# A change to a kernel

A Trainium2 kernel in Tile. Each change is traced through the code before it is run; then its result is given, and at the end why.

## The reference

~~~python
import math
import jax, jax.numpy as jnp
from jax import lax
import numpy as np
D_MODEL = 1024
BATCH = 1
SEQ = 512
DEPTH = 1
CHUNK = 64
D_RNN = 1280
H_RNN = 16
RNN_BLOCK = D_RNN // H_RNN
CONV_A = 4
LRU_C = 8.0
H_ATT = 16
HEAD_DIM = 64
D_ATT = H_ATT * HEAD_DIM
Q_BLOCK = 128
D_FF = 3 * D_MODEL
CONV_F = 3
N_BRANCH = 2
D_IN = 2 * D_RNN + 3 * D_ATT + H_ATT + N_BRANCH * D_MODEL
RMS_EPS = 1e-6
kernel_name = "hybrid_rglru_forgetting_attn_convffn_block"
def rms_norm(x, gain):
    xf = x.astype(jnp.float32)
    y = xf * lax.rsqrt(jnp.mean(xf * xf, axis=-1, keepdims=True) + RMS_EPS)
    return (y * gain.astype(jnp.float32)).astype(x.dtype)
def causal_dwconv(x, w, b):
    k_w, c = w.shape
    y = lax.conv_general_dilated(
        x, w[:, None, :].astype(x.dtype), window_strides=(1,), padding=[(k_w - 1, 0)],
        dimension_numbers=("NWC", "WIO", "NWC"), feature_group_count=c)
    return y + b.astype(x.dtype)
def rg_lru(xc, w_a, b_a, w_x, b_x, lam):
    bsz, s, _ = xc.shape
    xb = xc.reshape(bsz, s, H_RNN, RNN_BLOCK)
    r = jax.nn.sigmoid(jnp.einsum("bshi,hij->bshj", xb, w_a).reshape(bsz, s, D_RNN) + b_a)
    i = jax.nn.sigmoid(jnp.einsum("bshi,hij->bshj", xb, w_x).reshape(bsz, s, D_RNN) + b_x)
    log_a = -LRU_C * r.astype(jnp.float32) * jax.nn.softplus(-lam.astype(jnp.float32))
    a = jnp.exp(log_a)
    b_term = jnp.sqrt(-jnp.expm1(2.0 * log_a)) * (i * xc).astype(jnp.float32)
    def combine(left, right):
        a1, h1 = left
        a2, h2 = right
        return a1 * a2, a2 * h1 + h2
    _, h = lax.associative_scan(combine, (a, b_term), axis=1)
    return h.astype(xc.dtype)
def forgetting_attention(q, k, v, f_logit):
    bsz, s, _ = q.shape
    q = q.reshape(bsz, s, H_ATT, HEAD_DIM).transpose(0, 2, 1, 3)
    k = k.reshape(bsz, s, H_ATT, HEAD_DIM).transpose(0, 2, 1, 3)
    v = v.reshape(bsz, s, H_ATT, HEAD_DIM).transpose(0, 2, 1, 3)
    cum = jnp.cumsum(jax.nn.log_sigmoid(f_logit.astype(jnp.float32)), axis=1).transpose(0, 2, 1)
    scale = 1.0 / math.sqrt(HEAD_DIM)
    outs = []
    for blk in range(s // Q_BLOCK):
        qs, qe = blk * Q_BLOCK, (blk + 1) * Q_BLOCK
        sc = jnp.einsum("bhqd,bhkd->bhqk", q[:, :, qs:qe], k[:, :, :qe]).astype(jnp.float32) * scale
        sc = sc + cum[:, :, qs:qe, None] - cum[:, :, None, :qe]
        allowed = jnp.arange(qe)[None, :] <= jnp.arange(qs, qe)[:, None]
        sc = jnp.where(allowed, sc, -jnp.inf)
        p = jax.nn.softmax(sc, axis=-1).astype(v.dtype)
        outs.append(jnp.einsum("bhqk,bhkd->bhqd", p, v[:, :, :qe]))
    o = jnp.concatenate(outs, axis=2)
    return o.transpose(0, 2, 1, 3).reshape(bsz, s, D_ATT)
def setup_inputs(seed: int = 0) -> dict:
    key = jax.random.key(seed)
    ks = jax.random.split(key, 24)
    f32 = jnp.float32
    nrm = lambda k, shape, fan_in: jax.random.normal(k, shape, f32) * (fan_in ** -0.5)
    gain = lambda k: 1.0 + 0.05 * jax.random.normal(k, (DEPTH, D_MODEL), f32)
    small = lambda k, shape: 0.01 * jax.random.normal(k, shape, f32)
    u = jax.random.uniform(ks[9], (DEPTH, D_RNN), f32, 0.9, 0.999)
    a0 = u ** (1.0 / LRU_C)
    lru_lambda = jnp.log(a0) - jnp.log1p(-a0)
    return {
        "x": jax.random.normal(ks[0], (BATCH, SEQ, D_MODEL), f32),
        "mix_norm_pre": gain(ks[1]),
        "mix_norm_post": gain(ks[2]),
        "w_in": nrm(ks[3], (DEPTH, D_MODEL, D_IN), D_MODEL),
        "conv_a_w": nrm(ks[4], (DEPTH, CONV_A, D_RNN), CONV_A),
        "conv_a_b": small(ks[5], (DEPTH, D_RNN)),
        "w_rg_a": nrm(ks[6], (DEPTH, H_RNN, RNN_BLOCK, RNN_BLOCK), RNN_BLOCK),
        "b_rg_a": small(ks[7], (DEPTH, D_RNN)),
        "w_rg_x": nrm(ks[8], (DEPTH, H_RNN, RNN_BLOCK, RNN_BLOCK), RNN_BLOCK),
        "b_rg_x": small(ks[10], (DEPTH, D_RNN)),
        "lru_lambda": lru_lambda,
        "b_forget": jax.random.uniform(ks[11], (DEPTH, H_ATT), f32, 1.0, 4.0),
        "b_merge": small(ks[12], (DEPTH, N_BRANCH, D_MODEL)),
        "w_proj_a": nrm(ks[13], (DEPTH, D_RNN, D_MODEL), D_RNN),
        "w_proj_b": nrm(ks[14], (DEPTH, D_ATT, D_MODEL), D_ATT),
        "w_out": nrm(ks[15], (DEPTH, D_MODEL, D_MODEL), D_MODEL),
        "ffn_norm_pre": gain(ks[16]),
        "ffn_norm_post": gain(ks[17]),
        "w_up": nrm(ks[18], (DEPTH, D_MODEL, 2 * D_FF), D_MODEL),
        "conv_f_w": nrm(ks[19], (DEPTH, CONV_F, 2 * D_FF), CONV_F),
        "conv_f_b": small(ks[20], (DEPTH, 2 * D_FF)),
        "w_down": nrm(ks[21], (DEPTH, D_FF, D_MODEL), D_FF),
    }
def reference(x, mix_norm_pre, mix_norm_post, w_in, conv_a_w, conv_a_b, w_rg_a, b_rg_a,
              w_rg_x, b_rg_x, lru_lambda, b_forget, b_merge, w_proj_a, w_proj_b, w_out,
              ffn_norm_pre, ffn_norm_post, w_up, conv_f_w, conv_f_b, w_down):
    offs = np.cumsum([D_RNN, D_RNN, D_ATT, D_ATT, D_ATT, H_ATT, D_MODEL]).tolist()
    for layer in range(DEPTH):
        h = rms_norm(x, mix_norm_pre[layer])
        proj = jnp.einsum("bsd,de->bse", h, w_in[layer])
        xa, ga, q, k, v, f_logit, g_a, g_b = jnp.split(proj, offs, axis=-1)
        xc = causal_dwconv(xa, conv_a_w[layer], conv_a_b[layer])
        hr = rg_lru(xc, w_rg_a[layer], b_rg_a[layer], w_rg_x[layer], b_rg_x[layer], lru_lambda[layer])
        y_a = jax.nn.gelu(ga) * hr
        y_b = forgetting_attention(q, k, v, f_logit + b_forget[layer])
        merged = (jax.nn.sigmoid(g_a + b_merge[layer, 0]) * jnp.einsum("bse,ed->bsd", y_a, w_proj_a[layer])
                  + jax.nn.sigmoid(g_b + b_merge[layer, 1]) * jnp.einsum("bse,ed->bsd", y_b, w_proj_b[layer]))
        mix_out = jnp.einsum("bsd,de->bse", merged, w_out[layer])
        x = x + rms_norm(mix_out, mix_norm_post[layer])
        h = rms_norm(x, ffn_norm_pre[layer])
        up = jnp.einsum("bsd,df->bsf", h, w_up[layer])
        up = causal_dwconv(up, conv_f_w[layer], conv_f_b[layer])
        gate, val = jnp.split(up, 2, axis=-1)
        ffn_out = jnp.einsum("bsf,fd->bsd", jax.nn.gelu(gate) * val, w_down[layer])
        x = x + rms_norm(ffn_out, ffn_norm_post[layer])
    return x
_drawn_inputs = setup_inputs
def setup_inputs(seed=0):
    import zlib
    import numpy as np
    out = dict(_drawn_inputs(seed))
    spreads = {}
    factors = {'b_rg_a': 40.017, 'b_rg_x': 24.726, 'b_merge': 8.0, 'conv_f_b': 6.921}
    for name, (base, spread) in spreads.items():
        noise = np.random.default_rng([zlib.crc32(name.encode()), seed]).standard_normal(out[name].shape)
        drawn = base * np.exp(spread * noise) if base else spread * noise
        out[name] = __import__('jax').numpy.asarray(drawn.astype(out[name].dtype))
    for name, factor in factors.items():
        out[name] = (out[name] * factor).astype(out[name].dtype)
    return out
~~~

## The kernel

This version passes the check below. Parts that the changes do not touch are left out, as marked.

~~~python
from contextlib import ExitStack
import concourse.bass as bass
import concourse.tile as tile
from concourse import mybir
from concourse.masks import make_identity
from concourse._compat import with_exitstack
F32 = mybir.dt.float32
F32R = mybir.dt.float32r
BF16 = mybir.dt.bfloat16
AF = mybir.ActivationFunctionType
ALU = mybir.AluOpType
AX = mybir.AxisListType
PSUM = bass.MemoryType.PSUM
P = 128
S = 512
D = 1024
KD = D // P
NT = S // P
DR = 1280
TR = DR // P
# ... lines 21 to 23 left out
H = 16
# ... lines 25 to 27 left out
B_XA, B_GA, B_Q, B_K, B_MA, B_MB, B_V = 0, 10, 20, 28, 36, 44, 52
O_XA, O_GA, O_Q, O_K, O_V, O_F, O_MA, O_MB = 0, 1280, 2560, 3584, 4608, 5632, 5648, 6672
C_CAW, C_CAB, C_BA, C_BX, C_LAM = 0, 40, 50, 60, 70
C_CFW, C_CFB, C_MA, C_MB, C_BF = 80, 224, 272, 280, 288
NC = 289
# ... lines 33 to 43 left out
PO = [0, 128, 384, 768, 1280]
# ... lines 45 to 47 left out
HT = 64
def turns(ap, d=HT):
    if ap.shape[-1] == 2 * d:
        return ap.rearrange("p (a i) -> p i a", a=2)
    return ap.rearrange("p (t a i) -> p t i a", a=2, i=d)
def parted(ap, d=HT):
    if ap.shape[-1] == 2 * d:
        return ap.rearrange("p (i a) -> p a i", a=2)
    return ap.rearrange("p (t i a) -> p t a i", a=2, i=d)
# ... lines 57 to 60 left out
def placed(ap, d=HT):
    if ap.shape[-1] == 2 * d:
        return ap.rearrange("p (a i) -> p a i", a=2)
    return ap.rearrange("p (t a i) -> p t a i", a=2, i=d)
# ... lines 65 to 82 left out
):
    nc = tc.nc
    act, dve, pool, pe = nc.scalar, nc.vector, nc.gpsimd, nc.tensor
    cpool = ctx.enter_context(tc.tile_pool(name="consts", bufs=1))
    wpool = ctx.enter_context(tc.tile_pool(name="weights", bufs=4))
    pstk = ctx.enter_context(ExitStack())
    pspools = [pstk.enter_context(tc.tile_pool(name="psum", bufs=8, space=PSUM, reuse_waits="tile"))]
    small = ctx.enter_context(tc.tile_pool(name="small", bufs=4))
    def bank(name):
        return pspools[-1].tile([P, 512], F32, tag="ps", name=name)
# ... lines 93 to 101 left out
    cpt = cpool.tile([P, NC], F32, name="cpt")
# ... lines 103 to 160 left out
    def rows(w, k):
        return w[k * P : (k + 1) * P, :], (D,)
    order = [(f"xa{t}", *cols(w_in, B_XA + t)) for t in range(TR)]
# ... lines 164 to 234 left out
    def log1p_exp_neg(z, tl):
        y = tl("y")
        dve.scalar_tensor_tensor(out=y, in0=z, scalar=-1.0, in1=z, op0=ALU.mult, op1=ALU.max)
        act.activation(out=y, in_=y, func=AF.Exp, scale=-1.0)
        d = tl("d")
        dve.tensor_scalar(out=d, in0=y, scalar1=2.0, scalar2=None, op0=ALU.add)
        dve.reciprocal(d, d)
        s = tl("s")
        dve.tensor_tensor(out=s, in0=y, in1=d, op=ALU.mult)
        dve.tensor_tensor(out=d, in0=s, in1=s, op=ALU.mult)
        dve.tensor_scalar(out=y, in0=d, scalar1=1.0 / 17.0, scalar2=None, op0=ALU.mult)
        for c in (15, 13, 11, 9, 7, 5, 3):
            dve.scalar_tensor_tensor(out=y, in0=y, scalar=1.0 / c, in1=d, op0=ALU.add, op1=ALU.mult)
        dve.scalar_tensor_tensor(out=s, in0=y, scalar=1.0, in1=s, op0=ALU.add, op1=ALU.mult)
        return s
    mstk = ExitStack()
    gstk = ExitStack()
    hpool = mstk.enter_context(tc.tile_pool(name="hT", bufs=1))
    hh = hpool.tile([P, KD, S], F32R, name="hh")
    hl = hpool.tile([P, KD, S], F32R, name="hl")
    vpools = [mstk.enter_context(tc.tile_pool(name="vy0", bufs=4, reuse_waits="tile"))]
# ... lines 256 to 280 left out
    KH, SH = KD // 2, S // 2
    def sub(out, a, b):
        dve.tensor_tensor(out=out, in0=a, in1=b, op=ALU.subtract)
# ... lines 284 to 292 left out
    class Pair:
# ... lines 294 to 351 left out
        def sums_lo(self, i):
            tl = wpool.tile([P, D], F32R, tag="wl", name=self.name(f"tl{i}"))
# ... lines 354 to 428 left out
    with ExitStack() as rg:
        rt, ixt, tt = {}, {}, {}
        last_act = [None]
        with ExitStack() as r0:
            xpool = r0.enter_context(tc.tile_pool(name="xc", bufs=6, reuse_waits="tile"))
            gwpool = r0.enter_context(tc.tile_pool(name="rgw", bufs=2, reuse_waits="tile"))
# ... lines 435 to 450 left out
            def gate_prep(t):
# ... lines 452 to 461 left out
                tl = None
# ... lines 463 to 466 left out
                else:
                    tl = gwpool.tile([P, S], F32R, tag="halo_l", name=f"halo_l{t}", bufs=1)
# ... lines 469 to 475 left out
            def gate_mm(t):
                n = HROWS[t]
                gh, gl, th, tl = gw.pop(t)
# ... lines 479 to 494 left out
            with tc.tile_pool(name="pre", bufs=2, side="right", reuse_waits="tile") as pre, ExitStack() as wp:
                wpre = wp.enter_context(tc.tile_pool(name="wpre", bufs=2, side="right", reuse_waits="tile"))
# ... lines 497 to 517 left out
                ones = xpool.tile([P, S], F32R, tag="xc", name="ones")
# ... lines 519 to 537 left out
                def scaled(t, g):
                    c = HALVES[g]
                    dve.scalar_tensor_tensor(out=xns[t][:, c], in0=xts[t][:, c], scalar=rss[t], in1=pgain[g],
                                             op0=ALU.mult, op1=ALU.mult)
                def turn(t, g):
                    ptr[t, g] = turn_block(xns[t], t, g, "p")
                def evac_hi(t, g):
                    lasts[0] = turned_hi(ptr[t, g], t, g, hh)
                def evac_lo(t, g):
                    lasts[1] = turned_lo(ptr[t, g], t, g, hh, hl)
                def half(i, c):
                    project_half(pss[i], us[i].parts(), hh, hl, c)
                def by_kind(i, c, kinds):
                    wh, wl = us[i].parts()
                    for n, (w, h, k0, k1) in enumerate(kinds):
                        for k in range(k0, k1):
                            pe.matmul(pss[i][:, c], (wh, wl)[w][:, k], turns((hh, hl)[h][:, k, c]),
# ... lines 555 to 563 left out
                for c in HALVES:
                    pool.tensor_tensor(out=us[0].wl[:, c], in0=us[0].raw[:, c], in1=us[0].wh[:, c].bitcast(F32),
                                       op=ALU.subtract)
# ... lines 567 to 598 left out
                for t in (2, 3):
                    project(pss[t], us[t].parts(), hh, hl)
                man.close()
                for i in lasts:
                    after.enter_context(tc.issue_after(i.ins))
                lm = pre.tile([P, TR], F32, name="lm", bufs=1)
                lam = cpt[:, C_LAM : C_LAM + TR]
                l1p = log1p_exp_neg(lam, lambda n: pre.tile([P, TR], F32, name=f"lp_{n}_sp", bufs=1))
                dve.tensor_scalar(out=lm, in0=lam, scalar1=-1.0, scalar2=0.0, op0=ALU.mult, op1=ALU.max)
                dve.scalar_tensor_tensor(out=lm, in0=l1p, scalar=2.0, in1=lm, op0=ALU.mult, op1=ALU.add)
                dve.tensor_scalar(out=sp4, in0=lm, scalar1=4.0, scalar2=None, op0=ALU.mult)
                dve.tensor_scalar(out=sp8, in0=lm, scalar1=-8.0, scalar2=None, op0=ALU.mult)
                dve.tensor_scalar(out=hb, in0=cpt[:, C_MA : C_MA + 2 * KD], scalar1=0.5, scalar2=None, op0=ALU.mult)
# ... lines 612 to 621 left out
            rpool = rg.enter_context(tc.tile_pool(name="rgate", bufs=TR, side="right", reuse_waits="tile"))
            for t in range(NF, TR + NF):
                u = unit(order[t][0])
                if t - 3 < TR:
                    gate_prep(t - 3)
                if t < TR:
                    ps = bank(f"xa{t}")
                    project(ps, u, hh, hl)
# ... lines 630 to 637 left out
                if t < TR:
                    conv_a(t, ps)
                    next(ga)
                    split_a(t)
                else:
                    next(ga)
                next(ga, None)
        after.close()
        vpools.append(mstk.enter_context(tc.tile_pool(name="vy1", bufs=4, reuse_waits="tile")))
        rg2 = rg.enter_context(ExitStack())
        tpool = rg2.enter_context(tc.tile_pool(name="rtanh", bufs=TR, side="right", reuse_waits="tile"))
        gpool = rg2.enter_context(tc.tile_pool(name="gelu", bufs=2, side="right", reuse_waits="tile"))
        def batch(ops):
            with tc.issue_after(last_act[0].ins):
                for op in ops:
                    last_act[0] = op()
        def rg_tanh(t):
            tt[t] = tpool.tile([P, S], F32, tag="tt", name=f"tt{t}")
            return lambda: act.activation(out=tt[t], in_=rt[t], func=AF.Tanh, scale=sp4[:, t : t + 1])
        def rg_exp(t):
            return lambda: act.activation(out=rt[t], in_=rt[t], func=AF.Exp, scale=sp8[:, t : t + 1])
        def rg_sqrt(t):
            return lambda: act.activation(out=tt[t], in_=tt[t], func=AF.Sqrt)
        def inflow(t):
            dve.scalar_tensor_tensor(out=ixt[t], in0=rt[t], scalar=1.0, in1=ixt[t], op0=ALU.add, op1=ALU.mult)
        def scan(t):
            dve.tensor_tensor(out=tt[t], in0=tt[t], in1=ixt[t], op=ALU.mult)
            dve.tensor_tensor_scan(out=ixt[t], data0=rt[t], data1=tt[t], initial=0.0, op0=ALU.mult, op1=ALU.add)
        gas, yh, yl = {}, {}, {}
        def gate_out(t):
            gl = gpool.tile([P, S], F32, tag="gelu", name=f"gelu{t}")
            batch([lambda: act.activation(out=gl, in_=gas[t], func=AF.Gelu_apprx_tanh)])
            dve.tensor_tensor(out=gl, in0=gl, in1=ixt[t], op=ALU.mult)
            yh[t] = rpool.tile([P, S], F32R, tag="r", name=f"yh{t}")
            yl[t] = rpool.tile([P, S], F32R, tag="ix", name=f"yl{t}")
# ... lines 673 to 688 stand in the diff
            gas[t] = bank(f"ga{t}")
            w = unit(f"ga{t}")
            project(gas[t], w, hh, hl)
            background(2, w)
            sq, sc = steps.get(t, ((), ()))
            batch([rg_sqrt(i) for i in sq])
            for i in sc:
                scan(i)
            for i in outs.get(t, ()):
# ... lines 698 to 732 stand in the diff
        gates = Halved("g", lambda e: w_in[(B_MA if e[:2] == "ma" else B_MB) + int(e[2])], hh, hl)
        GP = [(f"{w}{e}", f"{w}{e + 1}") for w in ("ma", "mb") for e in range(0, 8, 2)]
        gp = {}
        dstk = mstk.enter_context(ExitStack())
# ... lines 737 to 762 stand in the diff
                gp[0].sums_hi(0)
                gp[0].sums_lo(0)
            elif step == 15:
                gp[0].sums_hi(1)
                gp[0].sums_lo(1)
        pps = {}
        for step, (e, half) in enumerate(PA_ORDER):
            if half == 0:
                pps[e] = bank(f"pa{e}")
            wh, wl = unit(f"pa{e}_{half}", min(2, len(PA_ORDER) - step))
            for i in range(5):
                k = 5 * half + i
                mm3(pps[e], wh[:, i], wl[:, i], turns(yh[k], SH), turns(yl[k], SH), k == 0, k == TR - 1)
            background(1, (wh, wl))
            if half == 1:
                act.copy(pa[:, e], pps[e])
            early_sums(step)
# ... lines 780 to 784 left out
    def gate_use(name, tg):
        e = int(name[2])
        if name[:2] == "ma":
            dve.scalar_tensor_tensor(out=pa[:, e], in0=tg, scalar=1.0, in1=pa[:, e], op0=ALU.add, op1=ALU.mult)
        else:
            nc.sync.dma_start(gmb[e], tg)
    def held(name, ahead):
        ps = bank(name)
        project(ps, unit(name, ahead), hh, hl)
        return ps
    def gate_epilogue(b, which, step):
        if b and step < 2:
            name = b.tiles[which == "c"]
            if step == 0:
# ... lines 799 to 802 left out
    def prep_alloc(p):
        bias = []
        for h in (2 * p, 2 * p + 1):
            B = bpool.tile([P, PO[NT]], F32, tag="B", name=f"B{h}")
            nc.gpsimd.dma_start(B, cnd[h : h + 1, :].partition_broadcast(P))
            bias.append(B)
        for B in bias:
            for b in (3, 2, 1, 0):
                diag = B[:, PO[b + 1] - P : PO[b + 1]]
# ... lines 812 to 814 left out
    with ExitStack() as g2:
        spool = g2.enter_context(tc.tile_pool(name="gsums", bufs=1, side="right", reuse_waits="tile"))
        gates.sh = [spool.tile([P, KH, SH], F32R, name=f"gsh{i}") for i in range(4)]
        gates.sl = [spool.tile([P, KH, SH], F32R, name=f"gsl{i}") for i in range(4)]
        gp[1] = Pair(gates, 1, GP[1])
        man = g2.enter_context(ExitStack())
        man.enter_context(tc.manual_schedule())
        for i, f in enumerate((fq[3], fq[0], fq[2], fq[1])):
            act.copy(gates.sh[i], f)
            sub(gates.sl[i], f, gates.sh[i].bitcast(F32))
        hfstk.close()
        st0pool = splitstk.enter_context(tc.tile_pool(name="gsplit0", bufs=2, side="right", reuse_waits="tile"))
        st1pool = splitstk.enter_context(tc.tile_pool(name="gsplit1", bufs=2, side="right", reuse_waits="tile"))
        gates.stpools = [st0pool, st1pool]
        gates.subtract = True
        none = Nothing()
        p, n = gp[0], gp[1]
# ... lines 832 to 846 left out
        gp[2] = Pair(gates, 2, GP[2])
        def more(j):
            if j + 3 < len(GP):
                gp[j + 3] = Pair(gates, j + 3, GP[j + 3])
            elif j + 2 < len(GP):
                pass
            elif j + 2 == len(GP):
                fetch(where["q1"])
        for j in range(len(GP)):
            period(gp[j], gp.get(j - 1), gp.get(j + 1, none), gp.get(j + 2, none), gate_epilogue, lambda: more(j))
            gp.pop(j - 1, None)
        splitstk.close()
        sumstk.close()
        bpool = bstk.enter_context(tc.tile_pool(name="bias", bufs=2, reuse_waits="tile"))
        bias = prep_alloc(0)
        b = gp.pop(len(GP) - 1)
# ... lines 863 to 867 left out
    with ExitStack() as at:
        at.enter_context(bstk)
        apool = at.enter_context(tc.tile_pool(name="attn", bufs=2, reuse_waits="tile"))
        def halves(ps, name):
            hi = apool.tile([P, S], F32R, tag=f"{name[0]}h", name=f"h_{name}", bufs=1)
            lo = apool.tile([P, S], F32R, tag=f"{name[0]}l", name=f"l_{name}", bufs=1)
            rounded.append(act.copy(by_fours(hi), fours(ps)))
            dve.tensor_tensor(out=by_fours(lo), in0=fours(ps), in1=by_fours(hi.bitcast(F32)), op=ALU.subtract)
            return hi, lo
        def scores(p, q, k, bias):
            regs = []
            for h in (2 * p, 2 * p + 1):
                b02, b1, b3 = bank(f"s{h}a"), bank(f"s{h}b"), bank(f"s{h}c")
                regs.append([b02[:, 0:128], b1[:, 0:256], b02[:, 128:512], b3])
            for b in (3, 2, 1, 0):
                w = P * (b + 1)
                for i, (l, r) in enumerate(((0, 0), (0, 1), (1, 0))):
                    for j in range(2):
                        c = slice(HD * j, HD * (j + 1))
                        pe.matmul(regs[j][b], q[l][c, b * P : w], turns(k[r][c, 0:w]), start=i == 0, stop=i == 2)
            res = []
            for j in range(2):
                h = 2 * p + j
                Pt = apool.tile([P, PO[NT]], F32, tag="P", name=f"P{h}", bufs=4)
                mx = small.tile([P, NT], F32, tag="mx", name=f"mx{h}")
                sm = small.tile([P, NT], F32, tag="sm", name=f"sm{h}")
# ... lines 894 to 902 left out
                res.append((Pt, sm))
            return res
        def normalise(pts):
            for Pt, sm in pts:
                dve.reciprocal(sm, sm)
                for b in (3, 2, 0, 1):
                    w = P * (b + 1)
                    dve.tensor_scalar(out=Pt[:, PO[b] : PO[b] + w], in0=Pt[:, PO[b] : PO[b] + w],
                                      scalar1=sm[:, b : b + 1], scalar2=None, op0=ALU.mult)
        def pt(p, pts):
            blocks = [PO[b] + kb * P for kb in (0, 1, 3, 2) for b in range(kb, NT)]
            tbs = [[bank(f"pt{2 * p + j}_{half}") for half in range(2)] for j in range(2)]
            rest = [bank(f"pt{2 * p}_r{half}") for half in range(2)]
# ... lines 916 to 922 left out
            for j in range(2):
                h = 2 * p + j
                th = apool.tile([P, PO[NT]], F32R, tag="PTh", name=f"PTh{h}")
                tl = apool.tile([P, PO[NT]], F32R, tag="PTl", name=f"PTl{h}")
                thv, tlv = (a.rearrange("p (i h c) -> p i h c", h=2, c=HD) for a in (th, tl))
                for i0, i1, src, o in ((0, 8, tbs[j], 0), (8, 10, rest, P * j)):
                    for half in range(2):
                        ps = src[half][:, o : o + (i1 - i0) * HD].rearrange("p (i c) -> p i c", c=HD)
                        copied[p] = act.copy(thv[:, i0:i1, half], ps)
                        dve.tensor_tensor(out=tlv[:, i0:i1, half], in0=ps, in1=thv[:, i0:i1, half].bitcast(F32), op=ALU.subtract)
                res.append((th, tl))
            return res
        def av(p, pts):
            y = apool.tile([P, S], F32, tag="y", name=f"y{p}", bufs=2)
            tmp = apool.tile([P, S], F32, tag="ytmp", name=f"ytmp{p}", bufs=1)
            for j in range(2):
                th, tl = pts[j]
                po = bank(f"av{2 * p + j}")
                for kb in range(NT):
                    st = vt[p][:, kb, 2 * j : 2 * j + 2, :].rearrange("p a b -> p (a b)")
                    d = slice(PTO[kb], PTO[kb] + S - kb * P)
                    pe.matmul(po[:, kb * P :], st, turns(th[:, d]), start=kb == 0, stop=False)
                    pe.matmul(po[:, kb * P :], st, turns(tl[:, d]), start=False, stop=kb == NT - 1)
                r = slice(HD * j, HD * (j + 1))
                o = slice(HD * (1 - j), HD * (2 - j))
                act.copy(tmp[r], po[o])
                dve.tensor_tensor(out=y[r], in0=po[r], in1=tmp[r], op=ALU.add)
            yb[p] = vpools[p // 4].tile([P, 2, S], F32R, tag="vy", name=f"yb{p}")
            act.copy(yb[p][:, 0], y)
            dve.tensor_tensor(out=yb[p][:, 1], in0=y, in1=yb[p][:, 0].bitcast(F32), op=ALU.subtract)
        pb, pbw = {}, {}
        def pb_part(e, ks):
            if e not in pb:
                pb[e] = bank(f"pb{e}")
                with ExitStack() as held_back:
                    if e == 2:
                        held_back.enter_context(tc.issue_after(copied[KD - 2].ins))
                    pbw[e] = unit(f"pb{e}", 1)
            wh, wl = pbw[e]
            for k in ks:
                mm3(pb[e], wh[:, k], wl[:, k], turns(yb[k][:, 0]), turns(yb[k][:, 1]), k == 0, k == KD - 1)
        rounded, copied = [], {}
        def behind(name, ahead=2):
            with tc.issue_after(rounded[-1].ins):
# ... lines 967 to 969 left out
        for p in range(KD):
# ... lines 971 to 975 left out
            if 0 < p < KD - 1:
                pq = bank(f"q{p + 1}")
                project(pq, (unit if p > 1 else behind)(f"q{p + 1}"), hh, hl)
            elif p:
# ... lines 980 to 982 left out
            if p < KD - 1:
                pk = bank(f"k{p + 1}")
                project(pk, behind(f"k{p + 1}", 2 if p else 0), hh, hl)
# ... lines 986 to 1000 left out
        for e in range(2):
            for w in pbw[e]:
                pe.matmul(pb[e], w[:, i], turns(yb[i][:, 0]), start=False, stop=False)
        for e in range(2):
            pe.matmul(pb[e], pbw[e][0][:, i], turns(yb[i][:, 1]), start=False, stop=False)
        pb_part(2, range(KD - 1))
        av(KD - 1, pts)
    ustk = ExitStack()
    h2pool = ustk.enter_context(tc.tile_pool(name="h2T", bufs=1, side="right", reuse_waits="tile"))
    h2h = h2pool.tile([P, KD, S], F32R, name="h2h")
    h2l = h2pool.tile([P, KD, S], F32R, name="h2l")
    mgpool = gstk.enter_context(tc.tile_pool(name="merged", bufs=1, side="right", reuse_waits="tile"))
# ... lines 1013 to 1019 left out
    dstk.close()
    for e in range(2):
        tg_load(e)
    for e in range(KD):
        tg_load(e + 2)
        pb_part(e, range(KD - 1 if e < 3 else 0, KD))
        tg = tgs[e]
        dve.scalar_tensor_tensor(out=tg, in0=tg, scalar=1.0, in1=pb[e], op0=ALU.add, op1=ALU.mult)
        pool.tensor_tensor(out=tg, in0=tg, in1=pa[:, e], op=ALU.add)
        act.copy(placed(mh[:, e]), parted(tg))
        dve.tensor_tensor(out=placed(ml[:, e]), in0=parted(tg), in1=placed(mh[:, e].bitcast(F32)), op=ALU.subtract)
    mstk.close()
    fstk = ctx.enter_context(ExitStack())
# ... lines 1033 to 1038 stand in the diff
            for hf in halves:
                c = slice(512 * hf, 512 * hf + 512)
                dst = acc[t][hf]
                pe.matmul(dst, ah[:, tok], turns(wh[:, c], SH), start=k == 0, stop=False)
                pe.matmul(dst, ah[:, tok], turns(wl[:, c], SH), start=False, stop=False)
                pe.matmul(dst, al[:, tok], turns(wh[:, c], SH), start=False, stop=k == nk - 1)
    ups = Halved("", lambda e: w_up[int(e[2:])], h2h, h2l)
    def up_pair(j):
        return Pair(ups, j, (f"up{j}", f"up{j + JF}"))
    turned, scaled2 = {}, {}
    with ExitStack() as mix:
        wfpools = [mix.enter_context(tc.tile_pool(name="wfirst0", bufs=1, reuse_waits="tile"))]
        wfpools.append(mix.enter_context(tc.tile_pool(name="wfirst1", bufs=1, reuse_waits="tile")))
        npool = mix.enter_context(tc.tile_pool(name="norm", bufs=2, reuse_waits="tile"))
        special["up0"], special[f"up{JF}"] = wfpools
        hf = npool.tile([P, KD, S], F32, name="hf", bufs=1)
        gb = [npool.tile([P, D], F32, name=f"gain{i}", bufs=1) for i in range(2)]
        nstk = ExitStack()
        n2pool = nstk.enter_context(tc.tile_pool(name="norm2", bufs=2, reuse_waits="tile"))
        for i in range(2):
            nc.sync.dma_start(gb[i], gains[i + 1 : i + 2, :].partition_broadcast(P))
        def mix_norm(t, acc):
            u = n2pool.tile([P, D], F32, tag="u", name=f"u{t}")
            xn = n2pool.tile([P, D], F32, tag="xn", name=f"xn2_{t}")
            s2 = small.tile([P, 2], F32, tag="s2", name=f"s2_mix{t}")
            for i, c in enumerate(HALVES):
                act.activation(out=xn[:, c], in_=acc[t][i], func=AF.Square, accum_out=s2[:, i : i + 1])
                dve.tensor_tensor(out=u[:, c], in0=acc[t][i], in1=gb[0][:, c], op=ALU.mult)
            yield
            ss = small.tile([P, 1], F32, tag="ss", name=f"ss_mix{t}")
            dve.tensor_tensor(out=ss, in0=s2[:, 0:1], in1=s2[:, 1:2], op=ALU.add)
            rs = rstd_of(ss, f"mix{t}", eps4)
            if t > 1:
                yield
            s3 = small.tile([P, 2], F32, tag="s2", name=f"s2_f{t}")
            for i, c in enumerate(HALVES):
# ... lines 1075 to 1080 stand in the diff
            rs = rstd_of(ss, f"f{t}")
            for c in HALVES:
                scaled2[t] = dve.scalar_tensor_tensor(out=xn[:, c], in0=x2t[:, t, c], scalar=rs, in1=gb[1][:, c],
                                                      op0=ALU.mult, op1=ALU.mult)
            yield
            turned[t] = to_channels(xn, t, h2h, h2l, hf, "f")
        def out_phase(ph, acc, steps):
            late = []
            for k in range(KD):
# ... lines 1090 to 1092 left out
                else:
                    late.append((k, mh[:, k], ml[:, k], wh, wl))
                for g in steps.get(k, ()):
                    next(g, None)
# ... lines 1097 to 1099 left out
        acc = [{t: [bank(f"wo{t}_{i}") for i in range(2)] for t in (0, 1)}]
        out_phase(0, acc[0], {})
        acc.append({t: [bank(f"wo{t}_{i}") for i in range(2)] for t in (2, 3)})
        g0, g1 = mix_norm(0, acc[0]), mix_norm(1, acc[0])
        next(g0)
        next(g1)
        out_phase(1, acc[1], {0: (g0, g1), 1: (g0, g1), 3: (g0,), 4: (g1,)})
        gstk.close()
        spool = ustk.enter_context(tc.tile_pool(name="sums", bufs=1, side="right", reuse_waits="tile"))
# ... lines 1109 to 1111 left out
        ups.tpool = ustk.enter_context(tc.tile_pool(name="tsum", bufs=3, side="right", reuse_waits="tile"))
        def token_sums(t):
# ... lines 1114 to 1117 left out
            dve.tensor_tensor(out=f21, in0=f11, in1=f21, op=ALU.subtract)
            dve.tensor_tensor(out=f11, in0=f22, in1=f11, op=ALU.subtract)
            dve.tensor_tensor(out=f12, in0=f12, in1=f11, op=ALU.subtract)
            yield
            for i, f in enumerate((f22, f11, f21, f12)):
                act.copy(sh[i][:, :, c1], f)
                dve.tensor_tensor(out=sl[i][:, :, c1], in0=f, in1=sh[i][:, :, c1].bitcast(F32), op=ALU.subtract)
        first = []
        def first_half(e, ready_only=False):
            first.append((bank(f"up{e}"), unit(f"up{e}", 0)))
            project_half(*first[-1], h2h, h2l, X)
        g2, g3 = mix_norm(2, acc[1]), mix_norm(3, acc[1])
        next(g2)
        next(g3)
# ... lines 1132 to 1134 left out
        for _ in range(2):
            next(g2)
            next(g3)
        first_half(1)
        next(g2)
        fetch(where[f"up{1 + JF}"], scaled2[2])
        next(g3)
        next(g2, None)
        fetch(where["up2"])
        first_half(1 + JF)
        next(g3, None)
# ... lines 1146 to 1149 left out
        next(s2)
        first_half(2 + JF)
        nstk.close()
        st1pool = ustk.enter_context(tc.tile_pool(name="strassen1", bufs=2, side="right", reuse_waits="tile"))
        ups.stpools = [ustk.enter_context(tc.tile_pool(name="strassen", bufs=2, side="right", reuse_waits="tile")), st1pool]
        with ExitStack() as later:
            for i in turned[NT - 1]:
                later.enter_context(tc.issue_after(i.ins))
# ... lines 1158 to 1161 left out
        with tc.manual_schedule():
            next(s2, None)
# ... lines 1164 to 1166 left out
            next(s3)
# ... lines 1168 to 1171 left out
            next(s3, None)
    ypool = fstk.enter_context(tc.tile_pool(name="ff", bufs=3, reuse_waits="tile"))
    ydram = ctx.enter_context(tc.tile_pool(name="ffd", bufs=1, space=bass.MemoryType.DRAM))
    yd = [ydram.tile([P, 2, S], F32, name=f"yd{j}") for j in range(JF // 2)]
    upool = ustk.enter_context(tc.tile_pool(name="up", bufs=3, reuse_waits="tile"))
# ... lines 1177 to 1181 left out
    def taps(e, ps, c):
        for j in (1, 0):
            s = 2 - j
            dve.scalar_tensor_tensor(out=c[:, s:], in0=ps[:, : S - s], scalar=col(C_CFW + 3 * e + j),
                                     in1=c[:, s:], op0=ALU.mult, op1=ALU.add)
    def gelu(g):
        last_act[0] = act.activation(out=g, in_=g, func=AF.Gelu_apprx_tanh)
    def glu(j, g, v):
        y = ypool.tile([P, S], F32, tag="yf", name=f"yf{j}", bufs=2)
        (dve if j == JF - 1 else pool).tensor_tensor(out=y, in0=g, in1=v, op=ALU.mult)
        (nc.gpsimd if j == JF - 1 else nc.sync).dma_start(yd[j // 2][:, j % 2], y)
    def up_epilogue(b, which, step):
        if which == "a" and step > 1 and not b:
            if step == 3:
# ... lines 1196 to 1198 left out
        elif b and step == 0:
# ... lines 1200 to 1202 left out
        elif b and step == 1:
            e, ps = (b.j, b.a) if which == "a" else (b.j + JF, b.c)
            taps(e, ps, b.u[which])
        elif b and step == 2:
            gelu(b.u["a"])
        elif b:
# ... lines 1209 to 1218 left out
    man2 = ExitStack()
# ... lines 1220 to 1248 left out
    m.sums(0)
    PRODUCTS = (1, 4, 5, 6, 7, 3, 2)
    WQ = {1: (0, 0), 2: (1, 0), 3: (1, 1), 4: 3, 5: 0, 6: 1, 7: 2}
    STEPS = [(n, m) for n in PRODUCTS for m in range(NS)]
    wd, yraw, yhl, dpools, LATE = {}, {}, {}, [], 4
    def load_w(i):
        if i < len(STEPS):
            n, m = STEPS[i]
            wd[i] = Split(td[WQ[n]][m] if n > 3 else down_block(*WQ[n], m), (2, DH), f"dn{n}_{m}")
# ... lines 1258 to 1272 stand in the diff
            y_hi(i)
            wd[i].lo(dve)
            y_lo(i)
    slot, kept = {}, {}
    def down_step(i, ts=(0, 1), c=None):
        n, m = STEPS[i]
        fresh = n in (1, 2, 4, 5)
        if m == 0 and fresh and ts[0] == 0:
            slot[n] = [bank(f"dn{n}_{t}") for t in range(2)]
            if n == 2:
                slot[n][1] = [slot[n][1], bank("dn2_2")]
        dst = slot[{6: 1, 7: 1, 3: 5}.get(n, n)]
        wh, wl = wd[i].parts()
        ah, al = yhl[i][:2]
        for t in ts:
# ... lines 1288 to 1291 left out
            for d, x in outs:
                h = slice(x.start // 2, x.stop // 2)
                for k in range(2):
                    first, last = fresh and m == k == 0, m == NS - 1 and k == 1
                    bh, bl = turns(wh[:, k], SH)[:, h], turns(wl[:, k], SH)[:, h]
# ... lines 1297 to 1300 left out
    def load(j):
        if NU < j < JF - 3:
            pairs[j + 3] = up_pair(j + 3)
        elif j == JF - 2:
# ... lines 1305 to 1307 left out
    with man2:
# ... lines 1309 to 1358 left out
        ustk.close()
        dpool = fstk.enter_context(tc.tile_pool(name="down", bufs=1, reuse_waits="tile"))
        dpools.append(dpool)
# ... lines 1362 to 1365 left out
        def minus(out, a, b):
            dve.scalar_tensor_tensor(out=out, in0=a, scalar=-1.0, in1=b, op0=ALU.mult, op1=ALU.subtract)
# ... lines 1368 to 1371 left out
        def s1(m):
            sub(q[1, 0, m], q[1, 1, m], q[1, 0, m])
# ... lines 1374 to 1383 left out
        def hold(i, ps):
            kept[i] = [dpool.tile([P, DH], F32, name=f"kept{i}_{t}") for t in range(2)]
            for t in range(2):
                act.copy(kept[i][t], ps[t])
        def fold(i, t, ps):
            dve.tensor_tensor(out=kept[i][t], in0=ps, in1=kept[i][t], op=ALU.add)
        s2o = {t: small.tile([P, 3], F32, name=f"s2_o{t}", bufs=1) for t in range(NT)}
        os = [dpool.tile([P, D], F32, name=f"o{t}") for t in range(NT)]
# ... lines 1392 to 1394 left out
        def gained(t, h, src):
            dve.tensor_tensor(out=os[t][:, HALVES[h]], in0=src, in1=gpost[:, HALVES[h]], op=ALU.mult)
        rso = {}
        def scale_of(t, third=None):
            ss = small.tile([P, 1], F32, tag="ss", name=f"ss_o{t}")
            dve.tensor_scalar(out=ss, in0=s2o[t][:, 0:1], scalar1=s2o[t][:, 1:2], scalar2=third, op0=ALU.add,
                              **({} if third is None else {"op1": ALU.add}))
            rso[t] = rstd_of(ss, f"o{t}")
        def finish(t, c, queue):
            dve.scalar_tensor_tensor(out=os[t][:, c], in0=os[t][:, c], scalar=rso[t], in1=x2t[:, t, c],
                                     op0=ALU.mult, op1=ALU.add)
# ... lines 1406 to 1412 stand in the diff
        gpost = dpool.tile([P, D], F32, name="gpost")
        for m in range(3):
            load_22(m)
        load_w(7)
        for m in range(NS):
            for i, f, a in ((1, load_22, (m,)), (6, load_q, (1, 0, m)), (12, load_q, (0, 0, m)), (19, load_12, (m,)),
                            (8, s1, (m,)), (14, s2, (m,)), (20, s3, (m,)), (26, s4, (m,))):
                if f is not load_22 or m > 2:
                    extra[i + m].append(lambda f=f, a=a: f(*a))
# ... lines 1422 to 1427 stand in the diff
        extra[at_[7] - 1].append(lambda: hold(6, slot[1]))
        for t in range(2):
            todo = []
            for h, n in ((1, 5), (0, 4)):
                todo += [lambda t=t, n=n: fold(n, t, slot[1][t]),
                         lambda t=t, h=h, n=n: (square(2 + t, h, kept[n][t]), gained(2 + t, h, kept[n][t]))]
            todo.append(lambda t=t: (scale_of(2 + t), finish_by_dma(2 + t, (nc.gpsimd, nc.sync)[t])))
            for i, f in enumerate(todo):
                extra[at_[3] + 4 * t + i].append(f)
        for t in range(2):
            a = at_[2] + 2 + t
            extra[a].append(lambda t=t: fold(6, t, slot[5][t]))
            extra[a].append(lambda t=t: (square(t, 1, kept[6][t]), gained(t, 1, kept[6][t])))
        for i in range(3, len(STEPS)):
# ... lines 1442 to 1444 left out
            if i < len(STEPS) - LATE:
                prep(i + 2)
                for f in extra[i]:
# ... lines 1448 to 1450 left out
        for i in range(len(STEPS) - LATE, len(STEPS)):
            for f in extra[i]:
# ... lines 1453 to 1462 left out
        def gained_part(t, c):
            dve.tensor_tensor(out=os[t][:, c], in0=kept[1][t][:, c], in1=gpost[:, c], op=ALU.mult)
# ... lines 1465 to 1477 left out
_INS = ["x", "gains", "cp", "w_in", "w_f", "rgw", "w_proj_a", "w_proj_b", "w_out", "w_up", "w_down"]
_OUTS = [((S, D), "float32")]
def _lay_out(ins):
    import numpy as np
    f = lambda n: np.asarray(ins[n])[0]
    cp = np.zeros((P, NC), np.float32)
    tiles = lambda v: v.reshape(-1, P).T
    cp[:, C_CAW:C_CAB] = f("conv_a_w").T.reshape(TR, P, 4).transpose(1, 0, 2).reshape(P, -1)
# ... lines 1486 to 1489 left out
    cp[:, C_CFW:C_CFB] = f("conv_f_w").T.reshape(2 * JF, P, 3).transpose(1, 0, 2).reshape(P, -1)
    cp[:, C_CFB:C_MA] = tiles(f("conv_f_b"))
    cp[:, C_MA:C_MB] = tiles(f("b_merge")[0])
    cp[:, C_MB:C_BF] = tiles(f("b_merge")[1])
    cp[:H, C_BF] = f("b_forget")
    rg = np.zeros((P, TR, 4, P), np.float32)
    for g, name in enumerate(("w_rg_a", "w_rg_x")):
        w = f(name)
        def block_rows(r0, r1, t, dst):
            for b in range(H):
# ... lines 1500 to 1512 left out
    def spread(w):
        return w.reshape(w.shape[0], -1, HB, 2).transpose(0, 1, 3, 2).reshape(w.shape)
    HB = 256
    r = {"x": f("x").reshape(NT, HT, 2, D).transpose(0, 2, 1, 3).reshape(S, D), "w_out": spread(f("w_out"))}
    def blocks(w, rows, cols):
        a = w.reshape(-1, rows // P, P, w.shape[1] // cols, cols).transpose(3, 0, 2, 1, 4)
        return a.reshape(-1, P, rows // P * cols)
    w = f("w_in")
    at = lambda o, n: w[:, o : o + n]
    tiled = [blocks(at(o, n), D, P) for o, n in ((O_XA, DR), (O_GA, DR), (O_Q, D), (O_K, D), (O_MA, D), (O_MB, D))]
    r["w_in"] = np.concatenate(tiled + [blocks(spread(at(O_V, D)), 2 * P, 512)])
    r["w_f"] = blocks(at(O_F, H), D, H)[0]
    r["w_proj_a"] = blocks(f("w_proj_a"), DR // 2, P)
    r["w_proj_b"] = blocks(f("w_proj_b"), D, P)
    r["w_up"] = blocks(f("w_up"), D, P)
    down = spread(f("w_down")).reshape(2, DF // 2, D)
    r["w_down"] = np.concatenate([blocks(d[:, c : c + D // 2], 2 * P, D // 2) for d in down for c in (0, D // 2)])
    r.update(gains=gains, cp=cp, rgw=rg)
    return r
def kernel(**inputs):
# ... lines 1533 to 1537 left out
    laid = _lay_out(inputs)
    nc = _bacc.Bacc("TRN2", target_bir_lowering=False, num_devices=1)
    arrays, args = {}, []
    for name in _INS:
        a = _np.ascontiguousarray(laid[name])
        arrays[f"in_{name}_dram"] = a
        args.append(nc.dram_tensor(f"in_{name}_dram", a.shape, _mybir.dt.from_np(a.dtype), kind="ExternalInput").ap())
    for i, (shape, dtype) in enumerate(_OUTS):
        dt = _mybir.dt.from_np(_np.dtype(dtype))
        args.append(nc.dram_tensor(f"out_{i}_dram", shape, dt, kind="ExternalOutput").ap())
# ... lines 1548 to 1552 stand in the diff
~~~

## The check

Each version is built for the chip and then run in the instruction-level simulator with its race detector on. The run must end, and the outputs must be finite and agree with the reference within bounds. A version can fail by a data race, a semaphore race, a deadlock, NaN or inf, wrong values, a read of memory that it has not written, or a refusal by the build. The simulator fills memory that was never written with NaN and refuses most reads of bytes that still belong to an earlier tile. Tile gives a tile its slot at its first write; tiles of one tag take their slots in the order in which the code first writes them, while other ready work may be reordered; a deadlock over slots is found when the kernel is built. The race detector takes semaphore waits and drains, with what follows from them, as order. Queue order serves between TensorE's matmuls and transposes, except in the row-tile case below; on another engine it does not order a compute instruction's write after an earlier compute instruction's read, whatever the distance. It also counts as data races, when nothing orders them, two engines on one PSUM bank and 32-partition quadrant, reads included; two matmuls from different row tiles of one tiling mode into one bank and quadrant; and two Pool instructions in which different Q7 cores both read or both write the same 16 partitions, the cores being counted from each operand's start partition. A wait on an engine's compute instruction covers its earlier compute instructions. Most reads of SBUF or PSUM bytes last written under another tensor's name are refused, padding included.

## Change 1, to the kernel above

~~~diff
--- before.py
+++ after.py
@@ -673,16 +673,54 @@
             act.copy(placed(yh[t], SH), parted(gl, SH))
             dve.tensor_tensor(out=placed(yl[t], SH), in0=parted(gl, SH), in1=placed(yh[t].bitcast(F32), SH),
                               op=ALU.subtract)
+        cnd = ctx.enter_context(tc.tile_pool(name="cnd", bufs=1, space=bass.MemoryType.DRAM)).tile([H, PO[NT]], F32, name="cnd")
+        def forget():
+            def tl(name, n=H, dt=F32):
+                return fpool.tile([P, S], dt, name=f"f_{name}")[0:n]
+            fr = tl("fr", P)[:, : KD * H].rearrange("p (k e) -> p k e", k=KD)
+            nc.sync.dma_start(fr, w_f)
+            fw = tl("fw", P, F32R)[:, : KD * 48].rearrange("p (k e) -> p k e", k=KD)
+            pool.memset(fw[:, :, H:32].bitcast(F32), 0.0)
+            act.copy(fw[:, :, 0:H], fr)
+            dve.tensor_tensor(out=fw[:, :, 32:48], in0=fr, in1=fw[:, :, 0:H].bitcast(F32), op=ALU.subtract)
+            yield
+            pf = bank("f")
+            for k in range(KD):
+                pe.matmul(pf[0:48], fw[:, k], turns(hh[:, k]), start=k == 0, stop=False)
+                pe.matmul(pf[0:48], fw[:, k], turns(hl[:, k]), start=False, stop=k == KD - 1)
+            z = tl("z")
+            yield
+            act.copy(z, pf[32:48])
+            dve.scalar_tensor_tensor(out=z, in0=pf[0:H], scalar=cpt[0:H, C_BF : C_BF + 1], in1=z, op0=ALU.add, op1=ALU.add)
+            with tc.issue_after(last_act[0].ins):
+                l1p = log1p_exp_neg(z, tl)
+            yield
+            dve.tensor_scalar(out=z, in0=z, scalar1=0.0, scalar2=None, op0=ALU.min)
+            dve.scalar_tensor_tensor(out=z, in0=l1p, scalar=-2.0, in1=z, op0=ALU.mult, op1=ALU.add)
+            ones = tl("ones")
+            pool.memset(ones, 1.0)
+            cum = tl("cum")
+            dve.tensor_tensor_scan(out=cum, data0=ones, data1=z, initial=0.0, op0=ALU.mult, op1=ALU.add)
+            keys = tl("keys")
+            dve.tensor_scalar(out=placed(keys), in0=parted(cum), scalar1=-8.0, scalar2=None, op0=ALU.mult)
+            for b in range(NT):
+                nc.sync.dma_start(cnd[:, PO[b] : PO[b + 1]], keys[:, : PO[b + 1] - PO[b]])
         v_out(0, pv)
         pv = v_start(1)
+        fstk0 = rg2.enter_context(ExitStack())
+        fpool = fstk0.enter_context(tc.tile_pool(name="forget", bufs=1, side="right", reuse_waits="tile"))
+        fg = forget()
         for u in range(4):
             w = unit(f"v1_{u}")
+            if u != 1:
+                next(fg, None)
             v_mm(u, pv, w)
             background(1, w)
             for t in range(5 * u // 2, 5 * (u + 1) // 2):
                 batch([rg_tanh(t), rg_exp(t)])
                 inflow(t)
         v_out(1, pv)
+        fstk0.close()
         steps = {0: (range(0, 4), ()), 1: (range(4, TR), range(0, 2)), 2: ((), range(2, 5)), 3: ((), range(5, 7)), 4: ((), range(7, 9)), 5: ((), range(9, TR))}
         outs = {2: (0,), 3: (1,), 4: (2, 3), 5: (4,), 6: (5,), 7: (6, 7), 8: (8,), 9: (9,)}
         for t in range(TR):
@@ -698,35 +736,6 @@
                 gate_out(i)
         papool = mstk.enter_context(tc.tile_pool(name="pa", bufs=1, reuse_waits="tile"))
         pa = papool.tile([P, KD, S], F32, name="pa")
-        cnd = ctx.enter_context(tc.tile_pool(name="cnd", bufs=1, space=bass.MemoryType.DRAM)).tile([H, PO[NT]], F32, name="cnd")
-        def forget():
-            def tl(name, n=H, dt=F32):
-                return tpool.tile([P, S], dt, tag="tt", name=f"f_{name}")[0:n]
-            fr = tl("fr", P)[:, : KD * H].rearrange("p (k e) -> p k e", k=KD)
-            nc.sync.dma_start(fr, w_f)
-            fw = tl("fw", P, F32R)[:, : KD * 48].rearrange("p (k e) -> p k e", k=KD)
-            pool.memset(fw[:, :, H:32].bitcast(F32), 0.0)
-            act.copy(fw[:, :, 0:H], fr)
-            dve.tensor_tensor(out=fw[:, :, 32:48], in0=fr, in1=fw[:, :, 0:H].bitcast(F32), op=ALU.subtract)
-            pf = bank("f")
-            for k in range(KD):
-                pe.matmul(pf[0:48], fw[:, k], turns(hh[:, k]), start=k == 0, stop=False)
-                pe.matmul(pf[0:48], fw[:, k], turns(hl[:, k]), start=False, stop=k == KD - 1)
-            z = tl("z")
-            act.copy(z, pf[32:48])
-            dve.scalar_tensor_tensor(out=z, in0=pf[0:H], scalar=cpt[0:H, C_BF : C_BF + 1], in1=z, op0=ALU.add, op1=ALU.add)
-            with tc.issue_after(last_act[0].ins):
-                l1p = log1p_exp_neg(z, tl)
-            dve.tensor_scalar(out=z, in0=z, scalar1=0.0, scalar2=None, op0=ALU.min)
-            dve.scalar_tensor_tensor(out=z, in0=l1p, scalar=-2.0, in1=z, op0=ALU.mult, op1=ALU.add)
-            ones = tl("ones")
-            pool.memset(ones, 1.0)
-            cum = tl("cum")
-            dve.tensor_tensor_scan(out=cum, data0=ones, data1=z, initial=0.0, op0=ALU.mult, op1=ALU.add)
-            keys = tl("keys")
-            dve.tensor_scalar(out=placed(keys), in0=parted(cum), scalar1=-8.0, scalar2=None, op0=ALU.mult)
-            for b in range(NT):
-                nc.sync.dma_start(cnd[:, PO[b] : PO[b + 1]], keys[:, : PO[b + 1] - PO[b]])
         tgpool = mstk.enter_context(tc.tile_pool(name="tg", bufs=3, reuse_waits="tile"))
         gdram = ctx.enter_context(tc.tile_pool(name="gdram", bufs=1, space=bass.MemoryType.DRAM))
         gmb = [gdram.tile([P, S], F32, name=f"gmb{e}") for e in range(KD)]
@@ -737,26 +746,25 @@
         sumstk, hfstk, splitstk, bstk = (ExitStack() for _ in range(4))
         fq = []
         def early_sums(step):
-            if step == 3:
-                forget()
+            if step == 0:
                 rg2.close()
                 gates.kpool = dstk.enter_context(tc.tile_pool(name="gkeep", bufs=2, reuse_waits="tile"))
                 gates.tpool = sumstk.enter_context(tc.tile_pool(name="gsum", bufs=2, reuse_waits="tile"))
                 hfpool = hfstk.enter_context(tc.tile_pool(name="hf", bufs=1, reuse_waits="tile"))
                 fq.extend(hfpool.tile([P, KH, SH], F32, name=f"hf{i}") for i in range(4))
-            elif 6 <= step < 10:
-                i = step - 6
+            elif step < 5:
+                i = step - 1
                 k, c = (slice(0, KH), slice(KH, KD))[i % 2], (X, Y)[i // 2]
                 dve.tensor_tensor(out=fq[i], in0=hh[:, k, c].bitcast(F32), in1=hl[:, k, c].bitcast(F32), op=ALU.add)
-            elif step == 10:
+            elif step == 5:
                 dve.tensor_tensor(out=fq[3], in0=fq[2], in1=fq[3], op=ALU.add)
                 sub(fq[2], fq[0], fq[2])
-            elif step == 11:
+            elif step == 6:
                 sub(fq[0], fq[3], fq[0])
                 sub(fq[1], fq[1], fq[0])
+            elif step == 11:
+                gp[0] = Pair(gates, 0, GP[0])
             elif step == 12:
-                gp[0] = Pair(gates, 0, GP[0])
-            elif step == 13:
                 gp[0].sums(0)
                 gp[0].sums(1)
             elif step == 14:
@@ -1033,6 +1041,13 @@
     xpool = fstk.enter_context(tc.tile_pool(name="x2", bufs=1, reuse_waits="tile"))
     x2t = xpool.tile([P, NT, D], F32, name="x2t")
     nc.sync.dma_start(x2t, xv)
+    x2d = ctx.enter_context(tc.tile_pool(name="x2d", bufs=1, space=bass.MemoryType.DRAM)).tile([S, D], F32, name="x2d")
+    x2n = x2d.rearrange("(t i a) d -> t a i d", a=2, i=HT)
+    def x2_out(t):
+        for a in range(2):
+            act.dma_start(x2n[t, a], x2t[HT * a : HT * (a + 1), t])
+    def x2_back(t):
+        nc.sync.dma_start(x2t[:, t], x2d[t * P : (t + 1) * P])
     def out_matmuls(acc, toks, k, ah, al, wh, wl, nk, halves=(0, 1)):
         for t in toks:
             tok = slice(t * P, (t + 1) * P)
@@ -1075,6 +1090,7 @@
                 dve.scalar_tensor_tensor(out=x2t[:, t, c], in0=u[:, c], scalar=rs, in1=x2t[:, t, c],
                                          op0=ALU.mult, op1=ALU.add)
                 act.activation(out=xn[:, c], in_=x2t[:, t, c], func=AF.Square, accum_out=s3[:, i : i + 1])
+            x2_out(t)
             yield
             ss = small.tile([P, 1], F32, tag="ss", name=f"ss_f{t}")
             dve.tensor_tensor(out=ss, in0=s3[:, 0:1], in1=s3[:, 1:2], op=ALU.add)
@@ -1258,15 +1274,13 @@
     def load_first(m):
         yraw[1, m] = ypool.tile([P, 2, SH], F32, tag="yr", name=f"yr{m}")
         nc.sync.dma_start(yraw[1, m], yd[m][:, :, X])
-    def tokens(y, order):
-        return order(y.rearrange("p k c -> p (k c)"))
     def y_hi(i):
         pl, b = (ypool, 3) if i < NS else (dpools[0], LATE)
         yhl[i] = [pl.tile([P, 2, SH], F32R, tag=f"a{x}", name=f"a{x}{i}", bufs=b) for x in "hl"]
         yhl[i].append(yraw[STEPS[i]])
-        act.copy(tokens(yhl[i][0], placed), tokens(yhl[i][2], parted))
+        act.copy(yhl[i][0], yhl[i][2])
     def y_lo(i):
-        sub(tokens(yhl[i][1], placed), tokens(yhl[i][2], parted), tokens(yhl[i][0].bitcast(F32), placed))
+        sub(yhl[i][1], yhl[i][2], yhl[i][0].bitcast(F32))
     def prep(i):
         if i < len(STEPS):
             wd[i].hi()
@@ -1406,7 +1420,7 @@
             queue.dma_start(ov[:, t, c], os[t][:, c])
         def finish_by_dma(t, queue):
             act.activation(out=os[t], in_=os[t], func=AF.Copy, scale=rso[t])
-            nc.gpsimd.dma_start(os[t], x2t[:, t], accum_op=ALU.add)
+            nc.gpsimd.dma_start(os[t], x2d[t * P : (t + 1) * P], accum_op=ALU.add)
             queue.dma_start(ov[:, t], os[t])
         extra = {i: [] for i in range(len(STEPS))}
         at_ = {n: NS * PRODUCTS.index(n) for n in PRODUCTS}
@@ -1422,6 +1436,8 @@
         extra[5].append(lambda: nc.sync.dma_start(gpost, gains[3:4, :].partition_broadcast(P)))
         extra[9].append(lambda: act.mul(gpost[:, DH:], gpost[:, DH:], -1.0))
         extra[9].append(lambda: act.activation(out=warm, in_=epst, func=AF.Sqrt))
+        for t in range(2):
+            extra[18 + 9 * t].append(lambda t=t: x2_back(t))
         extra[at_[4]].append(lambda: hold(1, slot[1]))
         extra[at_[5]].append(lambda: hold(4, slot[4]))
         extra[at_[6]].append(lambda: hold(5, slot[5]))
@@ -1548,5 +1564,4 @@
     with _tile.TileContext(nc) as tc:
         kernel_body(tc, *args)
     r = _run(nc, [arrays], core_ids=[0])
-    rows = r.results[0]["out_0_dram"].reshape(NT, 2, HT, D)
-    return rows.transpose(0, 2, 1, 3).reshape(1, S, D)
+    return r.results[0]["out_0_dram"][None]
~~~

### Trace

1. Hunks in the diff's order:
- `forget()` becomes a generator. It moves ahead of the second V pass and takes its scratch from a new pool `forget` (bufs=1, right side) instead of tag `tt`. It touches PSUM tag `ps`, the DRAM tile `cnd`, and `fr, fw, z, y, d, s, ones, cum, keys`.
- The `v1_{u}` loop advances it with `next(fg, None)` when `u != 1`. `fstk0.close()` follows `v_out(1, pv)`.
- The old `cnd` and `forget` block is removed.
- `early_sums` is renumbered: `rg2.close()` at step 0, `fq` work at steps 1 to 6, `Pair` at 11, its sums at 12.
- New DRAM tile `x2d`, view `x2n`, helpers `x2_out` and `x2_back`. `mix_norm` calls `x2_out(t)`.
- `y_hi` and `y_lo` lose the `placed`/`parted` order.
- `finish_by_dma` accumulates from `x2d`. `x2_back(0)` and `x2_back(1)` go to `extra[18]` and `extra[27]`.
- The host returns the output rows without a permutation.

2. Scratch tiles. Do nine names in a bufs=1 pool collide on one tag? `log1p_exp_neg(lam, lambda n: pre.tile([P, TR], F32, name=f"lp_{n}_sp", bufs=1))` keeps y, d and s live together with bufs=1 and no tag, so the name distinguishes the slots. The nine tiles are 2 KiB each, 18 KiB in all.

3. Space for them. Old peak over the moving part: `tpool` 20, `gpool` 4, `rpool` 40, `pa` 16 and `tg` 6 KiB, all open together, because `rg2.close()` came after `papool` and `tgpool` opened. New: 20 + 4 + 40 + 18 KiB during the V pass, with `pa` and `tg` opened only after `fstk0.close()`. 82 is below 86, with `hh`, `hl`, `vy0` and `vy1` common to both. The pool order on the right is rpool, tpool, gpool, forget, and forget is popped first, so the stack discipline holds.

4. Generator trips. The body has three bare `yield` lines, which gives four segments:
- Segment 1: `fr` load, memset, `fw` copy and subtract, up to the first `yield`.
- Segment 2: `pf = bank("f")`, sixteen matmuls, `z = tl("z")`, up to the second `yield`.
- Segment 3: `act.copy(z, pf[32:48])`, the bias add, `log1p_exp_neg`, up to the third `yield`.
- Segment 4: min, combine, `ones`, `cum`, `keys`, and the four `nc.sync.dma_start(cnd[:, PO[b] : PO[b + 1]], ...)`.

The loop is `for u in range(4)` with `if u != 1: next(fg, None)`.
- u=0 runs segment 1.
- u=1 does nothing.
- u=2 runs segment 2.
- u=3 runs segment 3 and stops at the third `yield`.

That is three calls for four segments.

5. Does anything else resume `fg`? `fg = forget()` only creates the generator. `v_out(1, pv)` and `fstk0.close()` do not advance it, since `fstk0` holds only the pool. The gate loop after it advances nothing, and the old call `forget()` in `early_sums` is deleted. Left-out lines are unchanged by the diff, and the name `fg` is new with it, so they cannot contain the missing call. Segment 4 is never traced.

6. Who then writes `cnd`? The only writers in the printed code are the four DMAs of segment 4. The passing code ran them at step 3 of `early_sums`. The reader is `nc.gpsimd.dma_start(B, cnd[h : h + 1, :].partition_broadcast(P))` in `prep_alloc`, first met through `bias = prep_alloc(0)`. Each B takes a whole row of 1280 floats (`PO[NT]`), none of which was written. `cnd` is internal DRAM, not an input, so the host fills nothing. The read happens on every schedule, because the writes do not exist as instructions. Here there is no first write.

7. Reads inside segments 1 to 3. `fw[:, :, H:32]` gets the memset, 0:16 the copy and 32:48 the subtraction, so the 48 stationary columns are all written. `pf[0:48]` is written before `pf[32:48]` and `pf[0:H]` are read. `hh` and `hl` are complete by then. No fault there.

8. `early_sums` indices. `elif step < 5` with `i = step - 1` gives i = 0, 1, 2, 3 for steps 1 to 4. Step 5 forms fq[3] and fq[2]; step 6 forms fq[0] and fq[1], in the former order. `rg2.close()` at step 0 comes after all `gate_out` calls have been traced. The `Pair` constructor now runs at step 11 rather than 12; its fetch lines are left out, so the weight slot order there cannot be confirmed.

9. Token order through the down product. The host lays x so that partition 64a+i of tile t holds token 128t+2i+a. `mh` is `placed` from `parted`, so the mix output rows match it. The up projection streams `turns(...)`, giving natural token columns for the conv, so `yd` is natural. With the plain copy in `y_hi`, stationary column j is token j, and `os[t]` comes out natural.

10. Does the residual match? `x2n[t, a]` addresses rows 128t+2i+a for i=0..63, and its source `x2t[HT * a : HT * (a + 1), t]` is partitions 64a+i. Both are [64, 1024]. Row 128t+2i+a receives token 2i+a of the tile, so `x2d` is natural. `x2_back` and `finish_by_dma` read rows 128t..128t+127. The host's dropped transpose agrees.

11. Order of these DMAs. The Trainium skill's DMA page says a DMA reading what another wrote needs a wait on its completion semaphore. `x2d` and `x2t` are pool tiles, so Tile tracks the write of `x2_out`, the read in `x2_back`, and the overwrite of `x2t` after its readers. `x2_out(t)` follows both halves of the residual add. `finish_by_dma` accumulates on GpSimd, as the same page requires for accumulation.

12. Do the `extra` slots execute? With `w_down` halves of 12 tiles taken two per m, NS is 6 and there are 42 steps. 18 and 27 lie below 38, inside the first loop, and precede the last steps where tiles 0 and 1 are finished.

13. Weighing. The token reorder closes on both sides. The certain fault is the generator left suspended at its third `yield`: `cnd` has no writer and `prep_alloc(0)` reads it. An unwritten read is the first form; NaN in the bias would be the consequence if the read were let through. The earlier `Pair` is only an unconfirmed point. The forecast is a failure by a read of never-written memory.

Verdict before the run: it reads memory that it has not written, or goes out of bounds (chance of passing: 3 in 100).

### Result

The version produced NaN or inf.

~~~text
NonfiniteError: cnd_1216 has 163840 nan elements, 100%
~~~

## Trying a fix

Steps 4 to 6 found this fault: three resumptions against three yields leave segment 4 untraced. The 163840 elements, 100%, of `cnd_1216` are 128 copies of 1280 unwritten floats, one row read by `prep_alloc`. A fourth resumption before `fstk0.close()` keeps the spacing and supplies the writes.

~~~diff
--- before.py
+++ after.py
@@ -721,4 +721,5 @@
                 inflow(t)
         v_out(1, pv)
+        next(fg, None)
         fstk0.close()
         steps = {0: (range(0, 4), ()), 1: (range(4, TR), range(0, 2)), 2: ((), range(2, 5)), 3: ((), range(5, 7)), 4: ((), range(7, 9)), 5: ((), range(9, TR))}
~~~

The added call runs the generator to its end, so all four DMAs fill the 1280 columns of `cnd` for 16 rows. The pool `forget` is still open, and `ones`, `cum` and `keys` already stand in the 18 KiB total. No PSUM bank is added. The remaining risk is a second fault hidden by the NaN, in the new `x2d` path or the token order; steps 9 and 10 hold on those, so passing is likely. Chance of passing: 87 in 100.

The patched version passed the check.

The run confirms that the missing fourth resumption was the whole fault for the check; the patched version was not run on a chip. The patch cures it: `cnd` is computed, and the change stays whole. Nothing is given up but that segment 4 is traced after `v_out(1, pv)`. Directly before that call is another place, with the pool also open. Dropping the condition `if u != 1` would also give four calls; that was not run.

## Why change 1 failed

The simulator fills memory that was never written with NaN, by the check's stated rule, and a generator's statements are traced only as far as it is resumed, by plain Python semantics.

Before the change `forget()` was a plain function called once in `early_sums`, so its last statements could not be left out.

On a chip (not run) the failing program also lacks the writes, so attention would take its forget bias from whatever that DRAM held. The code settles that as harm.

The trace in hindsight. The cause was reached in steps 4 to 6.

Step 13 is false in "An unwritten read is the first form": the check reported NaN elements in `cnd`, the form it had put second.

Steps 2 and 3 are false for the failing version in "18 KiB in all" and "20 + 4 + 40 + 18 KiB": `ones`, `cum` and `keys` belong to the untraced segment, so six tiles, 12 KiB, are made and the sum is 76. The patched version does have nine tiles and 82.

Step 8 left the `Pair` fetch open on left-out lines. The patched version keeps the renumbered steps and passes, which settles that for the check, as it does the token reorder and the new DMAs of steps 9 to 12.

To carry over. When straight code becomes a generator advanced by `next`, compare the number of yields it reaches, plus one, with the calls actually made, not counting skipped trips, and check that the last segment's writes occur before their reader and before the scratch pool closes.
